# A change to a kernel

A Trainium2 kernel in Tile. Each change is traced through the code before it is run; then its result is given, and at the end why.

## The inputs

From the reference program:

~~~python
D_MODEL = 1024
BATCH = 1
SEQ = 1024
DEPTH = 2
N_MIXERS = 2
EPS = 1e-6
A_EXPAND = 2
A_WIDTH = A_EXPAND * D_MODEL
A_CHUNK = 128
A_HEADS = 16
A_HEAD_DIM = A_WIDTH // A_HEADS
B_GROUPS = ((128, 1), (512, 4), (2048, 16))
B_N_GROUPS = len(B_GROUPS)
B_HEADS = 16
B_HEAD_DIM = 64
B_WIDTH = B_HEADS * B_HEAD_DIM
B_QKV = B_N_GROUPS * 3 * B_WIDTH
B_TOTAL_HEADS = B_N_GROUPS * B_HEADS
REL_BUCKETS = 32
REL_EXACT = 8
REL_MAX_DISTANCE = 1024
N_A_LAYERS = (DEPTH + 1) // 2
N_B_LAYERS = DEPTH // 2
NEG_INF = -1e30
DEPTH_2 = 1
N_META = 16
CHUNK = 128
PAD = CHUNK - N_META
HEAD_DIM = 64
SB_HEADS = 4
SB_W = SB_HEADS * HEAD_DIM
SSD_HEADS = 8
SSD_W = SSD_HEADS * HEAD_DIM
SSD_GROUPS = 2
SSD_STATE = 128
SSD_CONV = 4
SSD_CONV_DIM = SSD_W + 2 * SSD_GROUPS * SSD_STATE
HG_HEADS = 4
HG_DK = 64
HG_DV = 64
HG_W = HG_HEADS * HG_DV
D_MIX = SB_W + SSD_W + HG_W
D_FF = 4 * D_MODEL
TINY = 1e-30
_first_inputs = second_inputs
_narrow_inputs = second_inputs
def setup_inputs(seed=0):
    out = dict(first_inputs(seed))
    for name, value in second_inputs(seed + 1).items():
        if name != "x":
            out[name + "_2"] = value
    return out
def setup_inputs(seed=0):
    import zlib
    import numpy as np
    out = dict(_drawn_inputs(seed))
    spreads = {}
    factors = {'ssd_D_2': 29.437}
    for name, (base, spread) in spreads.items():
        noise = np.random.default_rng([zlib.crc32(name.encode()), seed]).standard_normal(out[name].shape)
        drawn = base * np.exp(spread * noise) if base else spread * noise
        out[name] = jnp.asarray(drawn.astype(out[name].dtype))
    for name, factor in factors.items():
        out[name] = (out[name] * factor).astype(out[name].dtype)
    return out
~~~

## The kernel

This version passes the check below. Parts that the changes do not touch are left out, as marked.

~~~python
from contextlib import ExitStack
import math
import numpy as np
import concourse.bass as bass
import concourse.tile as tile
from concourse import mybir
from concourse._compat import with_exitstack
F32 = mybir.dt.float32
F32R = mybir.dt.float32r
AF = mybir.ActivationFunctionType
ALU = mybir.AluOpType
PSUM = bass.MemoryType.PSUM
D = 1024
S = 1024
KT = 8
HALF = 512
NM = 16
EPS = 1e-6
BW = (383, 511, 127)
PHASES = {
    "A": ({"!": 0, "e": 3, "d": 6, "h": 2, "a": 16, "b": 16, "g": 4, "j": 2, "f": 2}, (4, 0),
# ... lines 22 to 39 stand in the diff
        self.hl = pool("hl", 16)
        self.dram = pool("dram", 1, space=bass.MemoryType.DRAM)
        nc = self.nc
# ... lines 43 to 57 stand in the diff
        return self.bins[b].tile(list(shape), dt, tag="bin", name=name)
    def ux(self, kind, k, name):
        b = self.roles[kind]
        return self.u(b[k % len(b)], name=name)
    def phase(self, name):
        if self.pools is not None:
# ... lines 64 to 68 left out
        for b, n in bins.items():
            if b == "!":
                self.const = pool("const", 1)
# ... lines 72 to 74 left out
        self.ps = pool("ps", psb, space=PSUM)
        self.pz = pool("pz", pzb, space=PSUM) if pzb else None
        self.pa = pool("pa", 8 - psb - pzb, space=PSUM)
    def weight(self, blk, hi_bufs=3, n=1024):
        nc, wp = self.nc, self.wp
        raw = wp.tile([128, n], F32, tag="wraw", name="wraw", bufs=2)
        nc.sync.dma_start(out=raw, in_=blk)
        hi = wp.tile([128, n], F32R, tag="whi", name="whi", bufs=hi_bufs)
        lo = wp.tile([128, n], F32R, tag="wlo", name="wlo", bufs=hi_bufs)
        nc.scalar.activation(out=hi, in_=raw, func=AF.Copy)
        nc.vector.tensor_tensor(out=lo, in0=raw, in1=hi.bitcast(F32), op=ALU.subtract)
# ... lines 86 to 92 stand in the diff
        nc = self.nc
        nc.scalar.activation(out=hl[0], in_=f, func=AF.Copy)
        (eng or nc.vector).tensor_tensor(out=hl[1], in0=f, in1=hl[0].bitcast(F32), op=ALU.subtract)
    def rsqrt(self, r, a, n):
        nc = self.nc
        p = a.shape[0]
        e = self.mhalf[0:p].to_broadcast([p, n])
        nc.gpsimd.tensor_tensor(out=r, in0=a, in1=e, op=ALU.pow)
        t = self.small.tile([128, n], F32, tag="rst%d" % n, name="rst")[0:p]
        for _ in range(2):
# ... lines 103 to 121 stand in the diff
        if first:
            nc.scalar.activation(out=acc, in_=x, func=AF.Square)
        else:
            sq = self.u("sq", name="sq")
            nc.scalar.activation(out=sq, in_=x, func=AF.Square)
            eng.tensor_tensor(out=acc, in0=acc, in1=sq, op=ALU.add)
    def prenorm(self, x, g, hT, meta=None):
        nc = self.nc
        acc = self.u("acc", name="acc")
        for k in range(KT):
            self.sumsq(acc, x[k], k == 0, nc.gpsimd)
        row = self.rstd_row(acc)
        for k in range(KT):
            f = self.u("nf", name="nf")
            nc.vector.scalar_tensor_tensor(out=f, in0=x[k], scalar=g[:, k:k + 1], in1=row, op0=ALU.mult, op1=ALU.mult)
            n = 0 if meta is None else NM
            h = self.hl.tile([128, 2, n + HALF], F32R, tag="hl", name="hT")
# ... lines 139 to 141 left out
            hT.append(h)
    def colvec(self, name, n):
        t = self.const.tile([128, n], F32, name=name)
        self.nc.sync.dma_start(out=t, in_=self.a[name])
        return t
    def layer_a(self, done):
        nc, tc, a = self.nc, self.tc, self.a
        gpre = self.colvec("gpre0", KT)
        gpost = self.colvec("gpost0", KT)
        hT = [[], []]
        load_x = self.loader(a["xT"])
# ... lines 153 to 158 stand in the diff
        for cb in range(8):
            w = [self.weight(a["wa_v"][cb, j]) for j in range(2)]
            for t in range(8):
                if cb % 2 == 0:
                    v[t, cb // 2] = self.u("ab"[cb // 4], name="v")
                ps = self.ps.tile([128, 256], F32, tag="ps", name="vps")
                for k in range(KT):
                    l = hT[t // 4][k][:, :, (t % 4) * 128:(t % 4 + 1) * 128]
                    rh, rl = (w[k // 4][i].rearrange("p (k n) -> p k n", k=4)[:, k % 4] for i in range(2))
                    self.mm3(ps, l[:, 0], l[:, 1], rh, rl, k == 0, k == KT - 1)
# ... lines 169 to 173 left out
        va = self.const.tile([128, 8], F32, tag="va", name="va")
        nc.vector.tensor_scalar(out=va, in0=mv[:, :, 1], scalar1=EPS, scalar2=None, op0=ALU.add)
        vr = self.const.tile([128, 8], F32, tag="vr", name="vr")
        self.rsqrt(vr, va, 8)
        wsc, sg, y = {}, {}, {}
        def spatial(c, half):
            if half == 0:
                gb = [self.u("g", name="gb") for _ in range(2)]
                for i in range(2):
                    nc.sync.dma_start(out=gb[i], in_=a["vn"][c:c + 1, i].to_broadcast([128, HALF]))
                bs = self.u("j", (128, 4, 128), name="bs")
                nc.sync.dma_start(out=bs, in_=a["bs"][c:c + 1].to_broadcast([128, 4, 128]))
                ws = self.u("f", name="ws")
                nc.sync.dma_start(out=ws, in_=a["ws"][c])
                wsc[c] = gb, bs, ws
            gb, bs, ws = wsc[c]
            sps = [self.pa.tile([128, HALF], F32, tag="pa", name="sps") for _ in range(4)]
# ... lines 191 to 205 left out
        def ug(hd):
            gt = {}
            for part in range(2):
                wh, wl = self.weight(a["wa_ug"][part, hd])
                for half in range(2):
                    ps = self.ps.tile([128, HALF], F32, tag="ps", name="ups")
                    for k in range(KT):
                        s = slice(k * 128, (k + 1) * 128)
                        self.mm3(ps, wh[:, s], wl[:, s], hT[half][k][:, 0], hT[half][k][:, 1], k == 0, k == KT - 1)
                    gt[part, half] = self.u("d", name="gt")
                    nc.scalar.activation(out=gt[part, half], in_=ps, func=AF.Silu if part else AF.Gelu_apprx_tanh)
            for half in range(2):
                nc.vector.tensor_tensor(out=gt[0, half], in0=gt[0, half], in1=gt[1, half], op=ALU.mult)
            return gt
        def fin(hd, gt):
            for half in range(2):
                nc.vector.tensor_tensor(out=sg[hd, half], in0=sg[hd, half], in1=gt[0, half], op=ALU.mult)
# ... lines 223 to 232 left out
        for _ in self.out_proj(a["wa_out"], 2, lambda half, k: y[half, k], gpost, load_x, done):
            pass
    def out_proj(self, w, npc, gety, gpost, getx, done):
        nc = self.nc
        yh, o, acc, xs = {}, {}, {}, {}
        def splits(half):
            for k in range(npc * KT):
# ... lines 240 to 253 stand in the diff
                return
            if m == 6:
                xs[half] = [getx(half, i) for i in range(KT)]
            u = self.ux("yo%d" % half, m, "yo")
            nc.scalar.activation(out=u, in_=ps, func=AF.Copy)
            if m == 0:
                acc[half] = self.u("acc", name="acc")
            self.sumsq(acc[half], u, m == 0, nc.vector)
            o[half, m] = u
# ... lines 263 to 292 stand in the diff
    def loader(self, src, kind=None):
        def get(half, k):
            t = self.ux(kind or "x%d" % half, k, "ld")
            self.nc.sync.dma_start(out=t, in_=src[k, :, half * HALF:(half + 1) * HALF])
# ... lines 297 to 300 left out
    def bias_tables(self):
        nc, a = self.nc, self.a
        tab = self.const.tile([33, 48], F32, name="tab")
# ... lines 304 to 306 left out
        for g in range(3):
# ... lines 308 to 313 left out
            nc.scalar.activation(out=e, in_=ps, func=AF.Copy)
            d = self.dram.tile([16, rows, w], F32, name="btab%d" % g)
            nc.sync.dma_start(out=d, in_=e.unsqueeze(1).to_broadcast([16, rows, w]))
            self.btab.append(d.rearrange("h q w -> h (q w)"))
    def bias_tile(self, t, g, hp, j):
        w, rows = BW[g], (128, 128, 64)[g]
        base = 128 if (g, j) == (1, 0) else 0
        src = self.btab[g][2 * hp:2 * hp + 2, base:base + rows * (w - 1)].rearrange("h (q w) -> q h w", w=w - 1)[:, :, 0:t.shape[2]]
        for i in range(128 // rows):
            self.nc.sync.dma_start(out=t[i * rows:(i + 1) * rows], in_=src)
    def layer_b(self, hT, x_dram, done):
        nc, a = self.nc, self.a
        gpost = self.colvec("gpost1", KT)
# ... lines 327 to 330 left out
        def order(g, half):
# ... lines 332 to 343 left out
        def project(*parts):
            ws = [self.weight(w) for w, _ in parts]
            for half in range(2):
                for (wh, wl), (_, fn) in zip(ws, parts):
                    ps = self.ps.tile([128, HALF], F32, tag="ps", name="bps")
# ... lines 349 to 391 left out
        def attend(g, hp, q, k, vt):
# ... lines 393 to 401 left out
            for b in range(2):
# ... lines 403 to 468 left out
                for dst, src in tok(g, b, og, po):
                    nc.scalar.activation(out=dst, in_=src, func=AF.Copy)
# ... lines 471 to 481 left out
        def rows(g, lse):
            d = [self.u("I", name="lrow") for _ in range(2)]
            for b in range(2):
                ps = self.pa.tile([128, HALF], F32, tag="pa", name="rows")
                lb = self.u("L", (128, 4, 2, 64), name="lb")
                src = lse[:, :, 4 * b:4 * b + 4].rearrange("p h u -> p u h").unsqueeze(3).to_broadcast([128, 4, 2, 64])
                if b:
                    nc.scalar.activation(out=lb, in_=src, func=AF.Copy)
# ... lines 490 to 492 left out
                    nc.tensor.matmul(ps[:, i * 128:(i + 1) * 128], lhsT=lb[:, i].rearrange("p h f -> p (h f)"), rhs=self.ident, is_transpose=True, start=True, stop=True)
                for dst, src in tok(g, b, d, ps):
                    nc.scalar.activation(out=dst, in_=src, func=AF.Copy)
# ... lines 496 to 503 stand in the diff
                nc.vector.tensor_tensor(out=m, in0=l[0], in1=l[1], op=ALU.max)
                nc.vector.tensor_tensor(out=m, in0=m, in1=l[2], op=ALU.max)
# ... lines 506 to 523 stand in the diff
                    nc.sync.dma_start(out=y_dram[hp, :, half * HALF:(half + 1) * HALF], in_=o[0])
        for hp in range(8):
            if hp == 0:
                self.exp_ln()
            gt = []
            def gate(half, ps):
# ... lines 530 to 536 left out
                gt.append(f)
            ogs, L = [], []
            for g in range(3):
                if hp == 0 and g == 0:
                    (q, pq), (k, pk), (vf, pv) = qk(g, hp, 0, -0.125), qk(g, hp, 1, 1.0), values(g, hp)
                    project(pq, pk, pv)
                else:
                    q, pq = qk(g, hp, 0, -0.125)
                    project(pq)
                    k, pk = qk(g, hp, 1, 1.0)
                    project(pk)
                    vf, pv = values(g, hp)
                    project(pv)
                vt = by_keys(vf)
                if g == 2 and hp < 7:
                    project((a["wb"][hp, 9], gate))
                with self.tc.high_priority():
                    og, lse = attend(g, hp, q, k, vt)
                if g == 2 and hp == 7:
                    project((a["wb"][hp, 9], gate))
                ogs.append(og)
                L.append(rows(g, lse))
            combine(hp, ogs, L, gt)
        load_y = self.loader(y_dram, "ld")
        for _ in self.out_proj(a["wb_out"], 1, lambda half, k: y_last[half] if k == 7 else load_y(half, k), gpost, self.loader(x_dram), done):
            pass
    def constant(self, name, shape, dt=F32):
        t = self.const.tile(list(shape), dt, name=name)
        (self.nc.sync if dt == F32 else self.nc.gpsimd).dma_start(out=t, in_=self.a[name])
        return t
    def small_t(self, shape, name, dt=F32, bufs=1):
        return self.small.tile(list(shape), dt, tag="s_" + name, name=name, bufs=bufs)
    def rstd_wide(self, ss, n):
        nc = self.nc
        N = ss.shape[1]
        a = self.u("P", name="ra")[:, 0:N]
        r = self.u("P", name="rr")[:, 0:N]
        nc.vector.tensor_scalar(out=a, in0=ss, scalar1=-0.5 / n, scalar2=-0.5 * EPS, op0=ALU.mult, op1=ALU.add)
# ... lines 575 to 578 left out
        nc.vector.scalar_tensor_tensor(out=r, in0=a, scalar=1.5, in1=r, op0=ALU.add, op1=ALU.mult)
        return r
    def store(self, dst, k, half, t):
        self.nc.sync.dma_start(out=dst[k, :, half * HALF:(half + 1) * HALF], in_=t)
# ... lines 583 to 597 stand in the diff
        qn, kn, on_sb, on_hg = vec[:, 52:53], vec[:, 53:54], vec[:, 54:56], vec[:, 56:58]
        nc.vector.tensor_scalar(out=qn, in0=qn, scalar1=0.125, scalar2=None, op0=ALU.mult)
        dtb = self.const.tile([128, 8], F32, name="dtb")
        nc.sync.dma_start(out=dtb, in_=a["dtb"].to_broadcast([128, 8]))
        alog = self.const.tile([128, 8], F32, name="alog")
        nc.sync.dma_start(out=alog, in_=a["alog"].to_broadcast([128, 8]))
        spill = self.dram.tile([8, 128, S], F32, name="spill")
        def project(w, meta=False):
            wh, wl = self.weight(w)
            for half, c0, c1 in ([(0, 0, 264), (0, 264, 528), (1, 0, 512)] if meta else [(0, 16, 528), (1, 0, 512)]):
                ps = self.ps.tile([128, c1 - c0], F32, tag="ps", name="pps")
                for k in range(KT):
                    s = slice(k * 128, (k + 1) * 128)
                    self.mm3(ps, wh[:, s], wl[:, s], hT[half][k][:, 0, c0:c1], hT[half][k][:, 1, c0:c1], k == 0, k == KT - 1)
                yield half, c0, ps
# ... lines 613 to 618 left out
        def by_tokens(ws, n, fn, lead=False):
            w = [self.weight(x, n=4 * n) for x in ws]
            for t in range(9):
# ... lines 622 to 625 left out
                for k in range(KT):
                    l = hT[half][k][:, :, c0:c0 + m]
                    rh, rl = (w[k // 4][i].rearrange("p (k n) -> p k n", k=4)[:, k % 4] for i in range(2))
                    self.mm3(ps[0:m], l[:, 0], l[:, 1], rh, rl, k == 0, k == KT - 1)
# ... lines 630 to 640 left out
        def conv_proj(i):
# ... lines 642 to 646 left out
            for half, c0, ps in project(a["w2"][8 + i], True):
# ... lines 648 to 652 left out
                for d in range(1, 4):
                    nc.vector.scalar_tensor_tensor(out=yc[:, d:n], in0=ps[:, 0:n - d], scalar=convw[:, i, 3 - d:4 - d], in1=yc[:, d:n],
                                                   op0=ALU.mult, op1=ALU.add)
                    if prev is not None:
                        nc.vector.scalar_tensor_tensor(out=yc[:, 0:d], in0=prev[:, 3 - d:3], scalar=convw[:, i, 3 - d:4 - d], in1=yc[:, 0:d],
                                                       op0=ALU.mult, op1=ALU.add)
                prev = last
                silu(parts(half, c0, n, m, t), yc, self.u("Q", name="ys")[:, 0:n], nc.gpsimd)
                yield
        def gate_proj(i):
            for half, c0, ps in project(a["w2"][4 + i if i < 4 else 12 + i]):
                t = self.u("Q", name="zs")
                silu([(t, 0, HALF)], ps, t, nc.vector)
                self.store(spill, i, half, t)
                yield
        def load_gate(i, half, b="Q"):
            t = self.u(b, name="gl")
            nc.sync.dma_start(out=t, in_=spill[i, :, half * HALF:(half + 1) * HALF])
            return t
        def out_norm(o, gcol, key, gate=None):
            half, k = key
            sq = self.u("Q", name="osq")
            nc.scalar.activation(out=sq, in_=o, func=AF.Square)
            ss = self.pa.tile([128, HALF], F32, tag="pa", name="oss")
            nc.tensor.matmul(ss, lhsT=blk64, rhs=sq, start=True, stop=True)
            rs = self.rstd_wide(ss, 64)
            t = self.u("YS", name="ys")
            nc.vector.scalar_tensor_tensor(out=t, in0=o, scalar=gcol, in1=rs, op0=ALU.mult, op1=ALU.mult)
            if gate is not None:
# ... lines 682 to 685 left out
        qk = {}
        vm = self.small_t((NM, 256), "vm")
        dtr = self.dtr
# ... lines 689 to 695 stand in the diff
                hl = [[self.u("SQ", dt=F32R, name="sqk") for _ in range(2)] for _ in range(2)]
                mhl = [self.small_t((128, NM), "skm%d" % i, F32R, bufs=2) for i in range(2)] if which else None
                for half, c0, ps in project(a["w2"][2 * which + p], which == 1):
                    n = ps.shape[1]
                    f = self.u("Q", name="f")[:, 0:n]
                    sq = self.u("Q", name="sq")[:, 0:n]
                    nc.scalar.activation(out=f, in_=ps, func=AF.Copy)
                    nc.scalar.activation(out=sq, in_=ps, func=AF.Square)
                    ss = self.pa.tile([128, n], F32, tag="pa", name="ss")
                    nc.tensor.matmul(ss, lhsT=blk64, rhs=sq, start=True, stop=True)
                    rs = self.rstd_wide(ss, 64)
                    nc.vector.scalar_tensor_tensor(out=f, in0=f, scalar=g, in1=rs, op0=ALU.mult, op1=ALU.mult)
                    if not which:
                        self.split(hl[half], f)
                        yield
# ... lines 711 to 714 left out
                    yield
                r.append((hl, mhl))
            qk[p] = r
        def sb_attend(p, half):
            (qhl, _), (khl, kmhl) = qk[p]
            o = self.pa.tile([128, HALF], F32, tag="pa", name="sbo")
            S2 = [self.pa.tile([128, HALF], F32, tag="pa", name="sbs") for _ in range(2)]
            nc.tensor.matmul(o, lhsT=zeros, rhs=zeros[:, 0:1].to_broadcast([1, HALF]), start=True, stop=False)
            for h in range(2):
                nc.tensor.matmul(S2[h], lhsT=zeros, rhs=zeros[:, 0:1].to_broadcast([1, HALF]), start=True, stop=True)
            for c in list(range(4 * half + 3, -1, -1)) + [-1]:
                col = max(0, 128 * (c - 4 * half)) if c >= 0 else 0
                n = HALF - col
# ... lines 728 to 791 left out
        def ssd_chunk(T, state, c):
# ... lines 793 to 807 left out
            for g in range(2):
# ... lines 809 to 825 left out
                er.append(e)
                gm.append(w)
                el.append(x)
            nc.scalar.activation(out=we, in_=we, func=AF.Exp)
            xe = self.u("R", (128, 8, 64), name="xe")[0:m]
            nc.vector.tensor_tensor(out=xe, in0=xdt, in1=we.unsqueeze(2).to_broadcast([m, 8, 64]), op=ALU.mult)
            if c >= 0:
                yp = self.pa.tile([128, 4, 128], F32, tag="pa", name="yp")
                for g in range(2):
                    cb = self.pa.tile([128, 128], F32, tag="pa", name="cb")
                    nc.tensor.matmul(cb, lhsT=feat(4 + g), rhs=feat(6 + g), start=True, stop=True)
                    nc.vector.tensor_tensor(out=gm[g], in0=gm[g], in1=cb.unsqueeze(1).to_broadcast([128, 4, 128]), op=ALU.mult)
# ... lines 838 to 842 left out
                for i in range(4):
                    nc.vector.scalar_tensor_tensor(out=feat(i), in0=feat(i), scalar=dsk[:, i:i + 1], in1=yp[:, i], op0=ALU.mult, op1=ALU.add)
# ... lines 845 to 850 left out
            for g in range(2):
                st = state[:, 4 * g:4 * g + 4]
                nc.vector.tensor_tensor(out=st, in0=st, in1=el[g].to_broadcast([128, 4, 64]), op=ALU.mult)
            nc.vector.tensor_tensor(out=state, in0=state, in1=up, op=ALU.add)
        def ssd_finish(half):
            for g in range(2):
                ss = self.pa.tile([128, HALF], F32, tag="pa", name="ss")
# ... lines 858 to 866 stand in the diff
                    t = xf[i][half]
                    nc.vector.scalar_tensor_tensor(out=t, in0=t, scalar=nw[:, i:i + 1], in1=rs, op0=ALU.mult, op1=ALU.mult)
# ... lines 869 to 875 stand in the diff
            vvm = self.u("LFM", name="vvm")[0:NM, 0:256]
            def ev_f(t, m, ps):
                ps = ps[0:m]
# ... lines 879 to 884 left out
                nc.vector.scalar_tensor_tensor(out=k, in0=ps, scalar=0.0, in1=l, op0=ALU.max, op1=ALU.add)
# ... lines 886 to 888 left out
            def ev_i(t, m, ps):
                d = vvm if t == 0 else vv[(t - 1) // 2][:, (t - 1) % 2]
                nc.scalar.activation(out=d, in_=ps[0:m], func=AF.Copy)
            H.append(((lfm, kkm, vvm), lf, kk, vv))
            for part, fn in ((0, ev_f), (2, ev_i)):
                yield from by_tokens(a["w2t"][part:part + 2], 256, fn)
        def hg_chunk(H, hst, c, yh, qh):
            L, K, V = H[0] if c < 0 else (x[c // 2][:, c % 2] for x in H[1:])
            m = NM if c < 0 else 128
            lh = self.hl.tile([128, 2, 256], F32R, tag="hl", name="lh")[0:m]
            self.split((lh[:, 0], lh[:, 1]), L)
            sp = self.pa.tile([128, 256], F32, tag="pa", name="sp")[0:m]
            for i in range(2):
                nc.tensor.matmul(sp, lhsT=low[0:m, 0:m], rhs=lh[:, i], start=i == 0, stop=i == 1)
# ... lines 903 to 909 left out
            if c < 0:
                nc.vector.memset(hst, 0.0)
                for h in range(2):
                    r = slice(64 * h, 64 * h + 64)
# ... lines 914 to 917 left out
            cs = slice(c % 4 * 128, c % 4 * 128 + 128)
            for mt in range(2):
                E = self.hl.tile([128, 2, 4, 128], F32, tag="hl", name="E")
                E = [E[:, j] for j in range(2)]
                for j in range(2):
                    ep = self.ps.tile([128, HALF], F32, tag="ps", name="ep")
                    for i in range(2):
                        nc.tensor.matmul(ep, lhsT=lh[:, i, mt * 128:(mt + 1) * 128], rhs=dmat[:, j], start=i == 0, stop=i == 1)
                    nc.scalar.activation(out=E[j].rearrange("p l t -> p (l t)"), in_=ep, func=AF.Exp)
# ... lines 927 to 929 left out
                nc.scalar.activation(out=kf, in_=kp, func=AF.Copy)
                qf = qh[mt][:, cs]
                Ek = self.hl.tile([128, 2, 4, 128], F32, tag="hl", name="Ek")
                Ek = [Ek[:, j] for j in range(2)]
                el = self.small_t((128, 1), "hel", bufs=4)
                nc.vector.tensor_copy(out=el, in_=E[1][:, 3, 127:128])
# ... lines 936 to 942 stand in the diff
                    r = slice(64 * h, 64 * h + 64)
                    sc = self.pz.tile([128, 288], F32, tag="pz", name="sc")
                    nc.tensor.matmul(sc[0:64, 192:256], lhsT=Ek[0][r, 0, 0:64], rhs=E[0][r, 0, 64:128], start=True, stop=True)
                    nc.tensor.matmul(sc[0:32, 256:288], lhsT=Ek[0][r, 1, 0:32], rhs=E[0][r, 1, 32:64], start=True, stop=True)
                    nc.tensor.matmul(sc[64:96, 256:288], lhsT=Ek[0][r, 1, 64:96], rhs=E[0][r, 1, 96:128], start=True, stop=True)
                    for lev in range(6):
                        for b in range(4):
                            bs = slice(32 * b, 32 * b + 32)
                            if lev == 5:
                                kl, ql = kf[r, bs], qf[r, bs]
                            else:
                                kl, ql = Ek[(lev + 2) // 4][r, (lev + 2) % 4, bs], E[(lev + 2) // 4][r, (lev + 2) % 4, bs]
                            nc.tensor.matmul(sc[bs, lev * 32:lev * 32 + 32], lhsT=kl, rhs=ql, start=True, stop=True)
                    w = self.u("HS", name="hw")
                    nc.vector.tensor_tensor(out=w[:, 0:192], in0=sc[:, 0:192], in1=lmask.rearrange("p l t -> p (l t)"), op=ALU.mult)
                    d = w[:, 192:224]
                    nc.vector.tensor_reduce(out=d, in_=w[:, 0:192].rearrange("p (l t) -> p t l", l=6), axis=mybir.AxisListType.X, op=ALU.add)
# ... lines 960 to 968 stand in the diff
                for h in range(2):
                    r = slice(64 * h, 64 * h + 64)
                    nc.vector.scalar_tensor_tensor(out=hst[r, mt, r], in0=hst[r, mt, r], scalar=el[r], in1=us[r, mt], op0=ALU.mult, op1=ALU.add)
        def mix(main, fill, r):
            n = 0.0
            for _ in main:
                n += r
                while n >= 1.0:
                    n -= 1.0
                    next(fill, None)
        def ssd_part():
            T = ssd_prepare()
            state = self.u("ST", (128, 8, 64), name="state")
            for c in range(-1, 8):
                ssd_chunk(T, state, c)
                yield
            ssd_finish(0)
            yield
            ssd_finish(1)
        def hg_part(half):
            if half == 0:
                H[1:] = [self.u("ST", (128, 4, 128), name="hst")[:, 0:2]]
                hg_chunk(H[0], H[1], -1, None, None)
                yield
            qh = [load_gate(4 + i, half, "QH") for i in range(2)]
            yh = [self.u("YH", name="yh") for _ in range(2)]
            for c in range(4 * half, 4 * half + 4):
                hg_chunk(H[0], H[1], c, yh, qh)
                yield
            for mt in range(2):
                out_norm(yh[mt], on_hg[:, mt:mt + 1], (half, 6 + mt), 6 + mt)
# ... lines 1000 to 1004 left out
        lead, after = by_tokens(a["w2v"], 264, ev_v, True), sb_proj(0)
# ... lines 1006 to 1012 left out
        while 1 not in qk:
# ... lines 1014 to 1024 left out
    def mlp(self, hT, x_dram):
        nc, a = self.nc, self.a
        x = [[None] * KT, [None] * KT]
        for half in range(2):
# ... lines 1029 to 1031 left out
        def up(g):
            r = [[None, None] for _ in range(4)]
            for ms in ([range(3), range(3, 4)] if g == 0 else [[m] for m in range(4)]):
                ws = [self.weight(a["w2_up"][4 * g + m, 0]) for m in ms]
                for half in range(2):
                    for (wh, wl), m in zip(ws, ms):
                        ps = self.ps.tile([128, HALF], F32, tag="ps", name="ups")
# ... lines 1039 to 1047 left out
        def down(g, r):
            for j in range(4):
                wh, wl = self.weight(a["w2_down"][g, j])
# ... lines 1051 to 1065 left out
    def norm_meta(self, g):
# ... lines 1067 to 1069 left out
        sq = self.const.tile([128, KT, NM], F32, name="sqmeta")
        nc.scalar.activation(out=sq, in_=xm, func=AF.Square)
        col = self.pa.tile([NM, 1], F32, tag="pa", name="mcol")
# ... lines 1073 to 1078 left out
        row = self.pa.tile([128, NM], F32, tag="pa", name="mrow")
        nc.tensor.matmul(row, lhsT=r.to_broadcast([NM, 128]), rhs=self.ident[0:NM, 0:NM], is_transpose=True, start=True, stop=True)
# ... lines 1081 to 1083 left out
    def norm_next(self, x, g, half, hT, x_dram, meta=None):
# ... lines 1085 to 1125 left out
def arrays(inp):
# ... lines 1127 to 1139 left out
    r["ws"] = c_(g("a_w_s")[0].reshape(4, 4, 128, 128).transpose(0, 3, 1, 2).reshape(4, 128, HALF))
    w = blocks(g("b_w_in")[0])[:, 0]
    wb = [w[s * 8:s * 8 + 8] for s in range(10)]
    r["wb"] = c_(np.stack(wb, 1))
    r["wb_out"] = blocks(g("b_w_out")[0])
    r["rel_bias"] = g("rel_bias")
    NEG = np.float32(-1e30)
    for i, (dil, first, n) in enumerate(((1, -64, 256), (4, -128, 384), (16, 0, 64))):
        e = np.arange(BW[i])
        rel = np.where(e < n, e, e - BW[i]) + first
        inside = np.abs(rel) <= 64
        n = np.abs(rel * dil)
        large = 8 + (np.log(np.maximum(n, 1) / 8) / math.log(128) * 8).astype(np.int64)
        bucket = np.where(rel > 0, 16, 0) + np.where(n < 8, n, np.minimum(large, 15))
        o = np.zeros((33, BW[i]), np.float32)
        o[bucket[inside], e[inside]] = -1.0
        o[32] = np.where(inside, 0.0, -NEG)
        r["bucket%d" % i] = o
    r["halves"] = c_((np.arange(128)[:, None] // 64 == np.arange(2)[None]).astype(np.float32))
    g2 = lambda n: np.asarray(inp[n + "_2"])[0]
    r["meta"] = c_(np.asarray(inp["meta_tokens_2"]).T.reshape(8, 128, NM).transpose(1, 0, 2))
# ... lines 1161 to 1164 left out
    r["w2"] = c_(np.concatenate([blocks(w[:, x:y])[:, 0] for x, y in ((0, 512), (768, 1280), (1280, 2304), (2312, 2568), (3080, 3336))]))
    r["w2v"] = part(c_(np.concatenate([w[:, 512:768], w[:, 2304:2312]], 1)), 264)
    r["w2t"] = part(c_(w[:, 2568:3080]), 256)
    r["w2_out"] = blocks(g2("w_out"))
    r["w2_up"] = blocks(g2("w_up"))
    r["w2_down"] = c_(g2("w_down").reshape(8, 4, 128, 4, 256).transpose(0, 3, 2, 1, 4).reshape(8, 4, 128, 1024))
    r["dtb"] = c_(g2("ssd_dt_bias")[None])
# ... lines 1172 to 1182 stand in the diff
    d = []
    for n in (64, 32, 16, 8, 4, 2, 1):
        mid = j // (2 * n) * (2 * n) + n - 1
        d.append(((j > mid) & (i > mid) & (i <= j)) | ((j <= mid) & (i > j) & (i <= mid)))
    d.append(i <= j)
    r["dmat"] = f(np.stack(d, 1).reshape(128, 2, HALF))
    i, j = np.arange(128)[:, None] % 32, np.arange(32)[None]
    d = [(i // (2 * n) == j // (2 * n)) & (i % (2 * n) < n) & (j % (2 * n) >= n) for n in (16, 8, 4, 2, 1)]
    d.append(i == j)
    r["lmask"] = f(np.stack(d, 1))
    r["vec2"] = c_(np.concatenate([g2("ssd_conv_w").reshape(4, 8, 128).transpose(2, 1, 0).reshape(128, 32), cols(g2("ssd_conv_b")),
                                   cols(g2("ssd_norm_w")), cols(np.repeat(g2("ssd_D"), 64)),
                                   f(np.arange(128)[:, None] // 32 == np.arange(4)[None]),
                                   np.tile(g2("sb_q_norm"), 2)[:, None], np.tile(g2("sb_k_norm"), 2)[:, None],
# ... lines 1197 to 1199 left out
def kernel(**inputs):
# ... lines 1201 to 1204 left out
    for name, a in arrays(inputs).items():
        feed["in_%s_dram" % name] = a
        aps[name] = nc.dram_tensor("in_%s_dram" % name, a.shape, F32, kind="ExternalInput").ap()
# ... lines 1208 to 1211 left out
    return np.ascontiguousarray(r.results[0]["out_0_dram"].reshape(D, S).T)[None]
~~~

## The check

Each version is built for the chip and then run in the instruction-level simulator with its race detector on. The run must end, and the outputs must be finite and agree with the reference within bounds. A version can fail by a data race, a semaphore race, a deadlock, NaN or inf, wrong values, a read of memory that it has not written, or a refusal by the build. The simulator fills memory that was never written with NaN and refuses most reads of bytes that still belong to an earlier tile. Tile gives a tile its slot at its first write; tiles of one tag take their slots in the order in which the code first writes them, while other ready work may be reordered; a deadlock over slots is found when the kernel is built.

## Change 1, to the kernel above

~~~diff
--- before.py
+++ after.py
@@ -22,18 +22,20 @@
           {"yo0": "b", "x0": "b", "yo1": "a", "x1": "a", "acc": "d", "nf": "e", "sq": "h"}),
     "B": ({"!": 0, "z": 5, "b": 13, "d": 5, "g": 4, "a": 12, "c": 3, "f": 4, "k": 6}, (4, 0),
           {"A": "a", "D": "b", "B": "b", "C": "c", "E": "z", "G": "g", "H": "d", "I": "k", "J": "z", "K": "f", "L": "d",
-           "yo0": "a", "x0": "aaaaffff", "yo1": "b", "x1": "bbbbbddd", "acc": "z", "nf": "z", "sq": "z", "ld": "cg"}),
+           "yo0": "a", "x0": "aaaaffff", "yo1": "b", "x1": "bbbbbddd", "acc": "z", "nf": "g", "sq": "k", "ld": "cg"}),
     "M": ({"x": 16, "l": 6, "y": 1, "t": 1, "n": 4, "p": 2, "q": 4, "s": 12, "!": 0}, (2, 2), {
         "SQ": "s", "VT": "s", "Q": "q", "R": "l", "ER": "n", "GM": "n", "P": "p", "S1": "l", "S3": "n", "ST": "t",
         "LF": "s", "KT": "s", "VV": "s", "LFM": "l", "HS": "n", "YH": "x", "QH": "x", "YS": "y",
         "x0": "x", "x1": "x", "acc": "y", "nf": "l", "sq": "p", "ld": "q"}),
     "F": ({"x": 16, "r1": 16, "r0": 16, "t": 3, "!": 0}, (4, 0), {}),
 }
+NOSYNC = mybir.DependencyInfo(mybir.DependencyClass.NoSync, mybir.DependencyReason.DATA)
 class Kern:
     def __init__(self, ctx, tc, a, out, stop=None):
         self.ctx, self.tc, self.nc = ctx, tc, tc.nc
         self.a, self.out, self.stop = a, out, stop
         self.pools = None
+        self.now, self.pending, self.times = 0.0, [], []
         pool = lambda name, bufs, **kw: ctx.enter_context(tc.tile_pool(name=name, bufs=bufs, **kw))
         self.gconst = pool("gconst", 1)
         self.wp = pool("w", 1)
@@ -43,15 +45,15 @@
         c = self.gconst.tile([128, 128], F32, name="ident")
         nc.sync.dma_start(out=c, in_=a["ident"])
         self.ident = c
-        self.ones128 = self.gconst.tile([128, 128], F32, name="ones128")
-        nc.vector.memset(self.ones128, 1.0)
+        self.ones = self.gconst.tile([128, 1], F32, name="ones")
+        nc.vector.memset(self.ones, 1.0)
         self.dtr = self.gconst.tile([128, 9, 8], F32, name="dtr")
         nc.vector.memset(self.dtr, 0.0)
         self.gmlp = self.gconst.tile([128, KT], F32, name="gmlp")
         nc.sync.dma_start(out=self.gmlp, in_=a["gmlp"])
         self.mhalf = self.gconst.tile([128, 1], F32, name="mhalf")
         nc.vector.memset(self.mhalf, -0.5)
-        self.ones = self.ones128[:, 0:1]
+        self.tri3 = self.gconst.tile([128, 3, 128], F32R, name="tri3")
         ctx.callback(lambda: self.pools.close())
     def u(self, b, shape=(128, HALF), dt=F32, name="u"):
         b = self.roles.get(b, b)
@@ -86,7 +88,10 @@
         return hi, lo
     def mm3(self, out, lh, ll, rh, rl, start, stop):
         mm = self.nc.tensor.matmul
-        mm(out, lhsT=lh, rhs=rh, start=start, stop=False)
+        i = mm(out, lhsT=lh, rhs=rh, start=start, stop=False)
+        while self.pending and self.pending[0][0] <= self.now:
+            self.tc.add_manual_dep(i.ins, self.pending.pop(0)[1], NOSYNC, reason="order")
+        self.now += 3 * rh.shape[-1] / 2400
         mm(out, lhsT=lh, rhs=rl, start=False, stop=False)
         mm(out, lhsT=ll, rhs=rh, start=False, stop=stop)
     def split(self, hl, f, eng=None):
@@ -103,19 +108,24 @@
             nc.vector.tensor_tensor(out=t, in0=r, in1=r, op=ALU.mult)
             nc.vector.scalar_tensor_tensor(out=t, in0=t, scalar=-0.5, in1=a, op0=ALU.mult, op1=ALU.mult)
             nc.vector.scalar_tensor_tensor(out=r, in0=t, scalar=1.5, in1=r, op0=ALU.add, op1=ALU.mult)
+    def in_time(self, i):
+        if self.times:
+            self.pending.append((self.times.pop(0), i.ins.name))
     def rstd_row(self, acc):
         nc = self.nc
         col = self.pa.tile([128, 4], F32, tag="pa", name="col")
         for t in range(4):
-            nc.tensor.matmul(col[:, t:t + 1], lhsT=acc[:, t * 128:(t + 1) * 128], rhs=self.ones, start=True, stop=True)
+            i = nc.tensor.matmul(col[:, t:t + 1], lhsT=acc[:, t * 128:(t + 1) * 128], rhs=self.ones, start=True, stop=True)
+        self.in_time(i)
         a = self.small.tile([128, 4], F32, tag="rsa", name="rsa")
         nc.vector.tensor_scalar(out=a, in0=col, scalar1=1.0 / D, scalar2=EPS, op0=ALU.mult, op1=ALU.add)
         r = self.small.tile([128, 4], F32, tag="rsr", name="rsr")
         self.rsqrt(r, a, 4)
         row = self.pa.tile([128, HALF], F32, tag="pa", name="row")
         for t in range(4):
-            nc.tensor.matmul(row[:, t * 128:(t + 1) * 128], lhsT=r[:, t:t + 1].to_broadcast([128, 128]),
+            i = nc.tensor.matmul(row[:, t * 128:(t + 1) * 128], lhsT=r[:, t:t + 1].to_broadcast([128, 128]),
                              rhs=self.ident, is_transpose=True, start=True, stop=True)
+        self.in_time(i)
         return row
     def sumsq(self, acc, x, first, eng):
         nc = self.nc
@@ -153,6 +163,7 @@
         for half in range(2):
             self.prenorm([load_x(half, k) for k in range(KT)], gpre, hT[half])
         self.bias_tables()
+        nc.gpsimd.dma_start(out=self.tri3, in_=a["tri3"])
         st = self.const.tile([128, 8, 4, 6], F32, tag="st", name="st")
         mv = self.const.tile([128, 8, 2], F32, tag="mv", name="mv")
         v = {}
@@ -240,14 +251,23 @@
                 t = self.hl.tile([128, 2, HALF], F32R, tag="hl", name="yh")
                 self.split((t[:, 0], t[:, 1]), gety(half, k))
                 yh[half, k] = t
-        def mtile(half, m, ws=None):
-            ps = self.ps.tile([128, HALF], F32, tag="ps", name="ops")
+        def products(half, m, ps, w, k0, k1):
             for j in range(npc):
-                wh, wl = ws or self.weight(w[m, j])
-                for k in range(KT):
-                    s = slice(k * 128, (k + 1) * 128)
+                for k in range(k0, k1):
+                    c = slice(k * 128, (k + 1) * 128)
                     t = yh[half, j * KT + k]
-                    self.mm3(ps, wh[:, s], wl[:, s], t[:, 0], t[:, 1], j == 0 and k == 0, j == npc - 1 and k == KT - 1)
+                    self.mm3(ps, w[j][0][:, c], w[j][1][:, c], t[:, 0], t[:, 1], j == 0 and k == 0, j == npc - 1 and k == KT - 1)
+        def mtile(half, m, ps=None, ws=None):
+            if ps is None:
+                ps = self.ps.tile([128, HALF], F32, tag="ps", name="ops")
+                for j in range(npc):
+                    wh, wl = self.weight(w[m, j])
+                    for k in range(KT):
+                        s = slice(k * 128, (k + 1) * 128)
+                        t = yh[half, j * KT + k]
+                        self.mm3(ps, wh[:, s], wl[:, s], t[:, 0], t[:, 1], j == 0 and k == 0, j == npc - 1 and k == KT - 1)
+            else:
+                products(half, m, ps, ws, KT - 1, KT)
             if gpost is None:
                 o[half, m] = getx(half, m)
                 nc.vector.tensor_tensor(out=o[half, m], in0=o[half, m], in1=ps, op=ALU.add)
@@ -263,30 +283,31 @@
         def post(half):
             if gpost is None:
                 return done(half, [o[half, m] for m in range(KT)])
-            x = xs.pop(half)
+            x, adds, tc = xs.pop(half), [], self.tc
+            self.times = [self.now + t for t in ((2.6,6,22,26) if half else (2.2,5.5,20.5,24.5))]
             row = self.rstd_row(acc[half])
             for m in range(KT):
                 u = o[half, m]
-                nc.vector.scalar_tensor_tensor(out=u, in0=u, scalar=gpost[:, m:m + 1], in1=row, op0=ALU.mult, op1=ALU.mult)
-                nc.vector.tensor_tensor(out=x[m], in0=x[m], in1=u, op=ALU.add)
+                i = nc.vector.scalar_tensor_tensor(out=u, in0=u, scalar=gpost[:, m:m + 1], in1=row, op0=ALU.mult, op1=ALU.mult)
+                if m > 1:
+                    tc.add_manual_dep(i.ins, adds[m - 2], NOSYNC, reason="order")
+                i = nc.vector.tensor_tensor(out=x[m], in0=x[m], in1=u, op=ALU.add)
+                adds.append(i.ins.name)
             done(half, x)
-        both = npc == 1 and gpost is not None
+        ahead = 3 if npc == 1 and gpost is not None else 0
         splits(0)
-        ws = self.weight(w[0, 0]) if both else None
-        mtile(0, 0, ws)
-        if both:
-            splits(1)
-            mtile(1, 0, ws)
-        yield
-        for m in range(1, KT):
-            mtile(0, m)
+        first = []
+        for m in range(ahead):
+            first.append((self.ps.tile([128, HALF], F32, tag="ps", name="ops"), [self.weight(w[m, 0])]))
+            products(0, m, *first[m], 0, KT - 1)
+        for m in range(KT):
+            mtile(0, m, *(first[m] if m < ahead else ()))
             yield
-        if not both:
-            splits(1)
-        if npc == 2:
+        splits(1)
+        if npc == 2 or gpost is not None and False:
             mtile(1, 0)
         post(0)
-        for m in range(0 if gpost is None else 1, KT):
+        for m in range(0 if gpost is None or not (npc == 2 or False) else 1, KT):
             mtile(1, m)
             yield
         post(1)
@@ -496,8 +517,9 @@
             return d
         y_last = {}
         def combine(hp, ogs, L, gt):
-            sub = nc.vector if hp == 7 else nc.gpsimd
             for half in range(2):
+                e = nc.gpsimd if half or hp < 7 else nc.vector
+                sub = nc.vector if hp == 7 and not half else nc.gpsimd
                 l = [L[g][half] for g in range(3)]
                 o = [ogs[g][half] for g in range(3)]
                 m = self.u("J", name="m")
@@ -506,18 +528,18 @@
                 for g in range(3):
                     sub.tensor_tensor(out=l[g], in0=l[g], in1=m, op=ALU.subtract)
                     nc.scalar.activation(out=l[g], in_=l[g], func=AF.Exp)
-                    nc.vector.tensor_tensor(out=o[g], in0=o[g], in1=l[g], op=ALU.mult)
-                nc.vector.tensor_tensor(out=l[0], in0=l[0], in1=l[1], op=ALU.add)
-                nc.vector.tensor_tensor(out=l[0], in0=l[0], in1=l[2], op=ALU.add)
+                    e.tensor_tensor(out=o[g], in0=o[g], in1=l[g], op=ALU.mult)
+                e.tensor_tensor(out=l[0], in0=l[0], in1=l[1], op=ALU.add)
+                e.tensor_tensor(out=l[0], in0=l[0], in1=l[2], op=ALU.add)
                 r = l[1]
                 nc.scalar.activation(out=r, in_=l[0], func=AF.Ln)
                 nc.scalar.activation(out=r, in_=r, func=AF.Exp, scale=-1.0)
-                nc.vector.tensor_tensor(out=l[0], in0=l[0], in1=r, op=ALU.mult)
+                e.tensor_tensor(out=l[0], in0=l[0], in1=r, op=ALU.mult)
                 nc.vector.scalar_tensor_tensor(out=l[0], in0=l[0], scalar=2.0, in1=r, op0=ALU.subtract, op1=ALU.mult)
-                nc.vector.tensor_tensor(out=o[0], in0=o[0], in1=o[1], op=ALU.add)
-                nc.vector.tensor_tensor(out=o[0], in0=o[0], in1=o[2], op=ALU.add)
-                nc.vector.tensor_tensor(out=o[0], in0=o[0], in1=l[0], op=ALU.mult)
-                nc.vector.tensor_tensor(out=o[0], in0=o[0], in1=gt[half], op=ALU.mult)
+                e.tensor_tensor(out=o[0], in0=o[0], in1=o[1], op=ALU.add)
+                e.tensor_tensor(out=o[0], in0=o[0], in1=o[2], op=ALU.add)
+                e.tensor_tensor(out=o[0], in0=o[0], in1=l[0], op=ALU.mult)
+                e.tensor_tensor(out=o[0], in0=o[0], in1=gt[half], op=ALU.mult)
                 if hp == 7:
                     y_last[half] = o[0]
                 else:
@@ -583,15 +605,12 @@
     def mixers(self, hT, y_dram, out):
         nc, a = self.nc, self.a
         blk64 = self.constant("blk64", (128, 128))
-        upper = self.constant("upper", (128, 128), F32R)
-        low = self.constant("low", (128, 128), F32R)
-        lowd = self.constant("lowd", (128, 128), F32R)
+        upper, low, lowd = (self.tri3[:, i] for i in range(3))
         tri = self.constant("tri", (128, 128))
         negtri = self.constant("negtri", (128, 128))
         negup = self.constant("negup", (128, 128))
-        dmat = self.constant("dmat", (128, 2, HALF), F32R)
         lmask = self.constant("lmask", (128, 6, 32))
-        zeros = self.constant("zeros", (1, 128), F32R)
+        zeros = low[0:1]
         vec = self.constant("vec2", (128, 58))
         convw = vec[:, 0:32].rearrange("p (k d) -> p k d", d=4)
         convb, nw, dsk, bmask = vec[:, 32:40], vec[:, 40:44], vec[:, 44:48], vec[:, 48:52]
@@ -689,7 +708,7 @@
         def ev_v(t, m, ps):
             dst = vm if t == 0 else vt[(t - 1) // 2][:, (t - 1) % 2]
             nc.scalar.activation(out=dst, in_=ps[0:m, 0:256], func=AF.Copy)
-            nc.vector.tensor_copy(out=dtr[0:m, t], in_=ps[0:m, 256:264])
+            nc.scalar.activation(out=dtr[0:m, t], in_=ps[0:m, 256:264], func=AF.Copy)
         def sb_proj(p):
             r = []
             for which, g in ((0, qn), (1, kn)):
@@ -858,9 +877,9 @@
                 for j in range(2):
                     t = xf[2 * g + j][half]
                     z = load_gate(2 * g + j, half)
-                    nc.vector.tensor_tensor(out=t, in0=t, in1=z, op=ALU.mult)
+                    nc.gpsimd.tensor_tensor(out=t, in0=t, in1=z, op=ALU.mult)
                     nc.scalar.activation(out=z, in_=t, func=AF.Square)
-                    nc.tensor.matmul(ss, lhsT=self.ones128, rhs=z, start=j == 0, stop=j == 1)
+                    nc.tensor.matmul(ss, lhsT=self.ones.to_broadcast([128, 128]), rhs=z, start=j == 0, stop=j == 1)
                 rs = self.rstd_wide(ss, 256)
                 for j in range(2):
                     i = 2 * g + j
@@ -869,7 +888,9 @@
                     self.store(y_dram, 2 + i, half, t)
         LN_TINY = float(np.log(np.float32(1e-30)))
         H = []
+        dmat = self.const.tile([128, 2, HALF], F32R, name="dmat")
         def hg_proj():
+            nc.gpsimd.dma_start(out=dmat, in_=a["dmat"])
             lf, kk, vv = ([self.u(b, (128, 2, 256), name=b) for _ in range(4)] for b in ("LF", "KT", "VV"))
             lm = self.u("LFM", name="lm")[0:NM]
             lfm, kkm = lm[:, 0:256], lm[:, 256:512]
@@ -936,7 +957,7 @@
                 nc.vector.tensor_tensor(out=Ek[0], in0=E[0], in1=kf.unsqueeze(1).to_broadcast([128, 4, 128]), op=ALU.mult)
                 nc.vector.tensor_tensor(out=Ek[1][:, 0:3], in0=E[1][:, 0:3], in1=kf.unsqueeze(1).to_broadcast([128, 3, 128]), op=ALU.mult)
                 for j in range(2):
-                    nc.vector.tensor_tensor(out=E[j], in0=E[j], in1=qf.unsqueeze(1).to_broadcast([128, 4, 128]), op=ALU.mult)
+                    (nc.vector if j else nc.gpsimd).tensor_tensor(out=E[j], in0=E[j], in1=qf.unsqueeze(1).to_broadcast([128, 4, 128]), op=ALU.mult)
                 op = self.pa.tile([128, 128], F32, tag="pa", name="op")
                 nc.tensor.matmul(op, lhsT=hst[:, mt], rhs=E[1][:, 3], start=True, stop=False)
                 for h in range(2):
@@ -960,9 +981,9 @@
                     ST = w[:, 256:384]
                     nc.gpsimd.tensor_tensor(out=ST.rearrange("p (b t) -> p b t", b=4), in0=d.unsqueeze(1).to_broadcast([128, 4, 32]),
                                             in1=bmask.unsqueeze(2).to_broadcast([128, 4, 32]), op=ALU.mult)
-                    nc.vector.tensor_copy(out=ST[0:64, 64:128], in_=sc[0:64, 192:256])
-                    nc.vector.tensor_copy(out=ST[0:32, 32:64], in_=sc[0:32, 256:288])
-                    nc.vector.tensor_copy(out=ST[64:96, 96:128], in_=sc[64:96, 256:288])
+                    nc.scalar.activation(out=ST[0:64, 64:128], in_=sc[0:64, 192:256], func=AF.Copy)
+                    nc.scalar.activation(out=ST[0:32, 32:64], in_=sc[0:32, 256:288], func=AF.Copy)
+                    nc.scalar.activation(out=ST[64:96, 96:128], in_=sc[64:96, 256:288], func=AF.Copy)
                     hh = 2 * mt + h
                     nc.tensor.matmul(op[r], lhsT=V[:, 64 * hh:64 * hh + 64], rhs=ST, start=False, stop=True)
                 nc.scalar.activation(out=yh[mt][:, cs], in_=op, func=AF.Copy)
@@ -1172,11 +1193,8 @@
     r["alog"] = c_(g2("ssd_A_log")[None])
     i, j = np.arange(128)[:, None], np.arange(128)[None]
     f = lambda m: c_(m.astype(np.float32))
-    r["zeros"] = np.zeros((1, 128), np.float32)
     r["blk64"] = f(i // 64 == j // 64)
-    r["upper"] = f(j > i)
-    r["low"] = f(i > j)
-    r["lowd"] = f(i >= j)
+    r["tri3"] = f(np.stack([j > i, i > j, i >= j], 1))
     r["tri"] = f(j >= i)
     r["negtri"] = np.where(j >= i, np.float32(0), NEG).astype(np.float32)
     r["negup"] = np.where(j > i, np.float32(0), NEG).astype(np.float32)
~~~

### Trace

1. The hunks, in order.
- Phase B roles: `nf` goes from bin `z` (5) to `g` (4), `sq` from `z` to `k` (6).
- `NOSYNC`, `now`, `pending`, `times` are added.
- `ones128` becomes `ones` [128,1]; `tri3` [128,3,128] F32R joins `gconst`.
- `mm3` adds order edges on its first matmul; `rstd_row` feeds `pending` through `in_time`.
- `layer_a` loads `tri3` by GpSimd DMA.
- `out_proj`: `products`, three `ps` tiles opened ahead, edges in `post`, new call order.
- `combine`: SBUF arithmetic moves to GpSimd.
- `mixers`: `upper`, `low`, `lowd`, `zeros` become views of `tri3`; the `dmat` load moves into `hg_proj`; PSUM copies move to ScalarE; two products move to GpSimd; `ss` takes a broadcast `ones`.
- `arrays`: `tri3` replaces four arrays.

2. Which way does a manual edge point? The call takes an instruction and a name. The builder's source is not among the printed lines, so both readings are tested. In `post`, `add_manual_dep(i.ins, adds[m - 2], ...)` joins scale m and add m-2. Add m-2 reads `o[half, m-2]` and `x[m-2]`; scale m reads `o[half, m]` and `row`. Neither feeds the other, and no tile is allocated in that loop, so neither direction forms a cycle.

3. The edges in `mm3`. `post(0)` sets four times, now+2.2, 5.5, 20.5, 24.5. One `mm3` with 512 columns adds 3·512/2400 = 0.64; one `mtile` adds 5.12 (npc 1) or 10.24 (npc 2). `rstd_row` in `post` queues two entries. A `prenorm` inside `done`, if called there, queues the other two; `done` is left out. For npc 1, half 0: 2.2 is reached at the fifth `mm3` of `mtile(1,0)`, 5.5 in `mtile(1,1)` (5.76), 20.5 in `mtile(1,4)`, 24.5 late in `mtile(1,4)` (24.96). Each edge joins a later-traced matmul and an earlier-traced `col` or `row` matmul.
- Reading one, the later matmul follows the earlier: every edge agrees with trace order.
- Reading two, the `row` matmul follows the later matmul: that needs `mtile(1,0..4)` to run without the slots `post(0)` frees. `yo1` is bin `b` with 13 slots and `ps` drains through ScalarE, so layer B allows it. The half 1 edges land in the next phase's matmuls, which may read `hT` made from `row`, and that would be a cycle.
The use in `post` (later instruction first, stored name of an earlier one second) and the wait until `self.now` passes a time both fit reading one. A residual risk of deadlock stays here.

4. The ahead section (npc 1, `gpost` set: layer B only). `first` holds 3 `ps` tiles of the 4 in phase B, each its own bank. `products(0, m, *first[m], 0, KT - 1)` binds ps, w, k0=0, k1=7; start is set at k=0 only. `mtile` then runs `products(half, m, ps, ws, 7, 8)` with start False and stop True. The three groups are open together but in different banks; the Trainium skill, PSUM page, states that a first matmul clears the written bits of its own bank only. Each sum covers k=0..7 once.

5. Weight slots in that section. `whi` and `wlo` have `bufs=3`, and three pairs live until their k=7 product. The fourth `weight`, in `mtile(0,3)`, needs the slot of m=0, freed by `mtile(0,0)`, which needs `yh[0,7]` from `splits(0)`, traced earlier. `wraw` (2 slots) is released after each split: raw 2 needs raw 0 gone, and hi/lo slot 0 is free. Three live of three fits.

6. Coverage of half 1. With npc 2: `mtile(1,0)`, `post(0)`, then range(1,8), since `not (True or False)` is False. With npc 1 and `gpost` set: the condition reads `False or (True and False)`, so no early call, and the range starts at 0. With `gpost` None and npc 1 the range starts at 0 too. All eight tiles run once, and `acc[1]` is made at m=0.

7. Does `splits(1)` fit in `hl` (16)? For npc 1 it is now traced after all of `mtile(0,·)`, so the 8 `yh` of half 0 can be released without any later work. Then `done(0)` may take 8 `hT`, beside 8 `yh` of half 1: 16. Previously both halves were split early, so the pressure at that point is no higher.

8. `y_last[1]` now lives until the later `splits(1)`. The bin of `og` is in the lines left out. If it is `a` (12): 8 `yo0`, 4 `x0` tiles and `y_last[1]` would be 13. The `x0` loads come at m=6, so `yo0` tile 7 would wait on `y_last[1]`; its reader, the split for k=7, needs only `hl` slot 16 of 16 and not that tile. Other ready work may be reordered, so this does not lock. If it is `b`, `yo1` starts after `splits(1)`.

9. Roles. `nf` shares `g` with the `ld` loads: odd k of `"cg"`, four tiles per half, each freed by its split. `splits(1)` is traced before `post(0)`, so `nf` follows them in order. `sq` in `k` is read once and freed. Bin `z` loses users.

10. `tri3`. A float32r destination needs the cast path; the Trainium skill, DMA page, ties that to GpSimd, and the load uses `nc.gpsimd`. The array is `np.stack([j > i, i > j, i >= j], 1)`, shape [128,3,128], in the order upper, low, lowd. It is written in `layer_a` into `gconst`, which outlives the phases. `zeros = low[0:1]` is row i=0 of `i > j`: all zero, shape [1,128], partition 0. Its growth is about 1 KiB per partition, while phase M's `const` drops three 512-byte tiles and `zeros`.

11. `dmat` is written at the head of `hg_proj` and read in `hg_chunk`, which takes `H[0]`, appended by `hg_proj` after that DMA.

12. Engine moves. In `combine`, `l` comes from `self.u("I")`, `o` from ScalarE copies into `og`, and `gt` holds `f`, whose making is left out; the old `sub` already shows `l` on GpSimd, and `gt` is a gate result kept over the head pair. The ops are mult, add, subtract with all operands on the same 128 partitions. In `ssd_finish`, `t` and `z` are SBUF; in `hg_chunk`, `E` is from `hl` and `qf` from `load_gate`. The `E[0]` update follows the read for `Ek[0]` through Tile's tracking.

13. ScalarE now reads `sc` while VectorE reads `sc[:, 0:192]` in the same bank; Tile serializes two engines on one bank of a tensor. The regions read were written by the three small matmuls, starting at partitions 0, 0 and 64. In `ev_v` both reads of `ps` are now on ScalarE.

14. `lhsT=self.ones.to_broadcast([128, 128])` repeats one column with step 0 along the free dimension. It is F32, matches `z`, gives 128 output partitions, and holds 1.0 from the memset. The Trainium skill does not say whether a zero step is limited for a plain matmul, so a small chance of refusal remains. No printed line still names `ones128`.

15. No printed line shows a certain fault. The possible ones, in the order met: a cycle or slot deadlock at build from the `mm3` edges (step 3) or the new order (steps 7, 8), then a refusal of the broadcast operand. The riskiest new access is the k=7 product onto a PSUM group left open, closed by each `first` entry taking its own `self.ps.tile(...)` bank and three weight pairs within `hi_bufs=3`. The version should pass.

Verdict before the run: it passes the check (chance of passing: 77 in 100).

### Result

The version passed the check.

## Why change 1 passed

A near version was refused by the build:

~~~text
ValueError: only gpsimd can initiate dmas that cast (dtypes that differ, or float32r to float32r), but attempted to cast in_=AP(tensor=DRamTensorHandle(name='in_upper_dram', shape=VecI64([128, 128]), dtype=dt.float32r, base_partition=0, manual_sbuf_range=None, manual_base_name=None, donated_from=None), offset=0, ap=[[128, 128], [1, 128]], const_val=None, runtime_checks=(), dep_tracking_offset=None) to out=AP(tensor=Tile(name='upper_18405', shape=VecI64([128, 128]), dtype=dt.float32r, base_partition=0, manual_sbuf_range=None, manual_base_name=None, donated_from=None), offset=0, ap=[[128, 128], [1, 128]], const_val=None, runtime_checks=(), dep_tracking_offset=None)
[cut]
~~~

From that version to this one (the hunks that bear on the fault; 6 others are left out):

~~~diff
--- before.py
+++ after.py
@@ -54,5 +54,5 @@
         self.mhalf = self.gconst.tile([128, 1], F32, name="mhalf")
         nc.vector.memset(self.mhalf, -0.5)
-        self.ones = self.ones128[:, 0:1]
+        self.tri3 = self.gconst.tile([128, 3, 128], F32R, name="tri3")
         ctx.callback(lambda: self.pools.close())
     def u(self, b, shape=(128, HALF), dt=F32, name="u"):
@@ -164,4 +164,5 @@
             self.prenorm([load_x(half, k) for k in range(KT)], gpre, hT[half])
         self.bias_tables()
+        nc.gpsimd.dma_start(out=self.tri3, in_=a["tri3"])
         st = self.const.tile([128, 8, 4, 6], F32, tag="st", name="st")
         mv = self.const.tile([128, 8, 2], F32, tag="mv", name="mv")
@@ -581,5 +585,5 @@
     def constant(self, name, shape, dt=F32):
         t = self.const.tile(list(shape), dt, name=name)
-        self.nc.sync.dma_start(out=t, in_=self.a[name].bitcast(dt))
+        (self.nc.sync if dt == F32 else self.nc.gpsimd).dma_start(out=t, in_=self.a[name])
         return t
     def small_t(self, shape, name, dt=F32, bufs=1):
@@ -602,13 +606,10 @@
         nc, a = self.nc, self.a
         blk64 = self.constant("blk64", (128, 128))
-        upper = self.constant("upper", (128, 128), F32R)
-        low = self.constant("low", (128, 128), F32R)
-        lowd = self.constant("lowd", (128, 128), F32R)
+        upper, low, lowd = (self.tri3[:, i] for i in range(3))
         tri = self.constant("tri", (128, 128))
         negtri = self.constant("negtri", (128, 128))
         negup = self.constant("negup", (128, 128))
-        dmat = self.constant("dmat", (128, 2, HALF), F32R)
         lmask = self.constant("lmask", (128, 6, 32))
-        zeros = self.constant("zeros", (1, 128), F32R)
+        zeros = low[0:1]
         vec = self.constant("vec2", (128, 58))
         convw = vec[:, 0:32].rearrange("p (k d) -> p k d", d=4)
@@ -888,5 +889,7 @@
         LN_TINY = float(np.log(np.float32(1e-30)))
         H = []
+        dmat = self.const.tile([128, 2, HALF], F32R, name="dmat")
         def hg_proj():
+            nc.gpsimd.dma_start(out=dmat, in_=a["dmat"])
             lf, kk, vv = ([self.u(b, (128, 2, 256), name=b) for _ in range(4)] for b in ("LF", "KT", "VV"))
             lm = self.u("LFM", name="lm")[0:NM]
@@ -1191,9 +1194,6 @@
     i, j = np.arange(128)[:, None], np.arange(128)[None]
     f = lambda m: c_(m.astype(np.float32))
-    r["zeros"] = np.zeros((1, 128), np.float32)
     r["blk64"] = f(i // 64 == j // 64)
-    r["upper"] = f(j > i)
-    r["low"] = f(i > j)
-    r["lowd"] = f(i >= j)
+    r["tri3"] = f(np.stack([j > i, i > j, i >= j], 1))
     r["tri"] = f(j >= i)
     r["negtri"] = np.where(j >= i, np.float32(0), NEG).astype(np.float32)
~~~

The change could most easily have broken at the loads into `F32R` tiles. It creates two of them, `tri3` and `dmat`, and writes out their DMAs by hand instead of calling `constant`.

The rule comes from the message: only gpsimd may start a DMA that casts, and float32r to float32r counts as a cast.

The near version's `constant` read `self.nc.sync.dma_start(out=t, in_=self.a[name].bitcast(dt))`. The bitcast made both sides float32r but did not remove the cast. The build stopped at `upper_18405`, loaded from `in_upper_dram`, the first `F32R` constant in `mixers`; `blk64` before it is `F32`.

The passing version has `nc.gpsimd.dma_start(out=self.tri3, in_=a["tri3"])` and `nc.gpsimd.dma_start(out=dmat, in_=a["dmat"])`. `upper`, `low` and `lowd` are views of `tri3`, and `zeros = low[0:1]` is row 0 of `i > j`, all zero. The original kernel loaded the same constants legally through `(self.nc.sync if dt == F32 else self.nc.gpsimd)`, a line this change leaves alone.

The pass covers the build and the simulator. The chip: not run.

The trace in hindsight. Step 10 decided it: a float32r destination casts, and `tri3` loads through `nc.gpsimd`. Step 11 checked the order of the `dmat` load but not its engine; that load is also on `nc.gpsimd`.

Step 9 miscounts: `getx`-style loads aside, `gety` in layer B returns `y_last[half]` for k == 7 instead of calling `load_y`, so the `ld` loads in bin `g` are k = 1, 3, 5, three tiles per half and not four. The error overstates the pressure on `g` and leaves the verdict unchanged.

Steps 2 and 3 inferred the edge direction from usage, without the builder's source. Step 3 also rested on the left-out `done`, step 8 on the unprinted bin of `og`, and step 12 on the left-out making of `gt`.

The pass settles the doubts of step 15 for build and simulator: no cycle from the `mm3` edges, no slot deadlock from the new order, no refusal of `self.ones.to_broadcast([128, 128])` as `lhsT`. That zero-step operand on a chip: not run.

To carry over. When a change adds or moves a DMA into a float32r tile, check that it is issued from `nc.gpsimd`; bitcasting the source to float32r does not make it a plain copy, and the build refuses it from `nc.sync`.
